# A change to a kernel

A Trainium2 kernel in raw Bass. Each change is traced through the code before it is run; then its result is given, and at the end why.

## The inputs

From the reference program:

~~~python
D_MODEL = 1024
BATCH = 1
SEQ = 512
DEPTH = 2
CONF_WIDTH = 512
CONF_KERNEL = 31
SC_WIDTH = 512
SC_KERNEL = 3
MLA_HEADS = 8
QK_NOPE = 64
QK_ROPE = 32
V_HEAD = 64
Q_LORA = 384
KV_LORA = 256
MLA_WIDTH = MLA_HEADS * V_HEAD
ROPE_THETA = 10000.0
Q_BLOCK = 128
N_BRANCH = 3
LN_EPS = 1e-5
RMS_EPS = 1e-6
DEEPNORM_ALPHA = (2 * DEPTH) ** 0.25
DEEPNORM_BETA = (8 * DEPTH) ** -0.25
ADA_SCALE = 0.5
IN_SIZES = (2 * CONF_WIDTH, CONF_WIDTH, 3 * SC_WIDTH, SC_WIDTH, Q_LORA, KV_LORA, QK_ROPE, MLA_WIDTH, N_BRANCH * D_MODEL)
D_IN = 2 * CONF_WIDTH + CONF_WIDTH + 3 * SC_WIDTH + SC_WIDTH + Q_LORA + KV_LORA + QK_ROPE + MLA_WIDTH + N_BRANCH * D_MODEL
CTX_LEN = 256
GRID_W = 64
N_MIXERS = 2
EXPAND = 2
D_INNER = EXPAND * D_MODEL
MLSTM_HEADS = 4
MLSTM_HEAD_DIM = D_INNER // MLSTM_HEADS
CHUNK = 64
CONV_K = 3
FOURIER_GROUPS = 8
FOURIER_GROUP_DIM = D_INNER // FOURIER_GROUPS
N_MLSTM_LAYERS = (DEPTH + 1) // 2
N_FOURIER_LAYERS = DEPTH // 2
EPS = 1e-6
H = MLSTM_HEADS
def setup_inputs(seed=0):
    out = dict(first_inputs(seed))
    for name, value in second_inputs(seed + 1).items():
        if name != "x":
            out[name + "_2"] = value
    return out
def setup_inputs(seed=0):
    import zlib
    import numpy as np
    out = dict(_drawn_inputs(seed))
    spreads = {}
    factors = {'b_ada': 8.0,
     'conv_a_w': 2.808,
     'conv_a_b': 8.0,
     'ln_a_g': 8.0,
     'ln_a_b': 8.0,
     'q_norm_g': 8.0,
     'kv_norm_g': 8.0,
     'w_uq': 8.0,
     'w_ukv': 4.372,
     'w_c_out': 4.558,
     'm_conv_b_2': 3.446,
     'm_b_i_2': 8.0}
    for name, (base, spread) in spreads.items():
        noise = np.random.default_rng([zlib.crc32(name.encode()), seed]).standard_normal(out[name].shape)
        drawn = base * np.exp(spread * noise) if base else spread * noise
        out[name] = __import__('jax').numpy.asarray(drawn.astype(out[name].dtype))
    for name, factor in factors.items():
        out[name] = (out[name] * factor).astype(out[name].dtype)
    return out
~~~

## The kernel

This version passes the check below. Parts that the changes do not touch are left out, as marked.

~~~python
from contextlib import ExitStack
import numpy as np
import concourse.bass as bass
from concourse import mybir
F32 = mybir.dt.float32
F32R = mybir.dt.float32r
I32 = mybir.dt.int32
ACT = mybir.ActivationFunctionType
ALU = mybir.AluOpType
AX = mybir.AxisListType.X
D = 1024
KT = D // 128
S = 512
L1 = 2
# ... lines 15 to 20 left out
LN_EPS, RMS_EPS = 1e-5, 1e-6
THETA = 10000.0
SM_SCALE = (NOPE + ROPE) ** -0.5
# ... lines 24 to 28 left out
MH = 4
# ... lines 30 to 35 left out
BLK = 1024
POOL_PIECE = 256
RING = 3
# ... lines 39 to 41 left out
ADA_PARTS = 3 * D // S
PER_LAYER = 87
PER_HEAD_A, PER_HEAD_B = 9, 12
BASE_A = L1 * PER_LAYER
# ... lines 46 to 68 left out
        self.n, self.at, self.known = 0, {}, known
# ... lines 70 to 76 left out
        assert label not in self.at, label
        self.at[label] = self.n
    def when(self, *label):
        return self.known[label] if self.known is not None else 1
def program(nc, io, known):
    ctx = ExitStack()
    with ctx:
        base = (nc.sbuf_base + 63) // 64 * 64
        names = [0]
        def at(offset, shape, dtype=F32):
            names[0] += 1
            return nc.alloc_sbuf_tensor_at(f"t{names[0]}_{offset}", list(shape), dtype, offset=base + offset)
        def sem(name):
            return ctx.enter_context(nc.semaphore(name))
        KB = 1024
        R_H, R_U, R_W = 0, 16 * KB, 48 * KB
        R_ADA, R_L, R_B = 84 * KB, 92 * KB, 122 * KB
        R_T, R_Q, R_V, R_C = 138 * KB, 148 * KB, 180 * KB, 196 * KB
        T = 2 * KB
        x = at(R_H, [128, KT, S])
        uH, uL = at(R_U, [128, KT, S], F32R), at(R_U + 16 * KB, [128, KT, S], F32R)
# ... lines 98 to 123 left out
        tmp = [at(R_T + T * i, [128, S]) for i in range(5)]
# ... lines 125 to 127 left out
        sq_t = (tmp[0], tmp[1], tmp[4])
# ... lines 129 to 135 left out
        ident, mask, ones = (at(R_C + T + 512 * i, [128, 128]) for i in range(3))
# ... lines 137 to 142 left out
        ada = at(o_small + 384, [128, 5, 3 * KT])
# ... lines 144 to 149 left out
        o_acc = o_small
        ada_acc = [at(R_ADA + 2 * T + T * k, [128, S]) for k in range(2)]
        ada_turned = at(o_acc, [128, S])
        ada_quarters = at(o_acc + T, [128, 14 * 16])
        fold = at(o_acc + T + 896, [128, 128])
        o_small += 2 * T
        assert base + o_small <= nc.sbuf_usable_end, o_small
        banks = [ctx.enter_context(nc.psum_tensor(f"bank{i}", [128, 512], F32)) for i in range(8)]
        x_park = nc.dram_tensor("x_park", [KT, 128, S], F32, kind="Internal").ap()
        pe_done, act_done, dve_done = sem("pe_done"), sem("act_done"), sem("dve_done")
# ... lines 160 to 162 left out
        shift_landed, scale_landed = ([[sem(f"{n}_landed{g}{half}") for half in range(2)] for g in range(4)] for n in ("shift", "scale"))
# ... lines 164 to 166 left out
        x_landed = [sem(f"x_landed{i}") for i in range(KT)]
        x_parked, x_front_back, x_back, out_stored = sem("x_parked"), sem("x_front_back"), sem("x_back"), sem("out_stored")
        cH2, cL2 = at(84 * KB, [128, KT, CTX], F32R), at(92 * KB, [128, KT, CTX], F32R)
# ... lines 170 to 176 stand in the diff
        xm_f = [at((166 + 3 * i) * KB, [128, SEQ]) for i in range(2)]
        gate_v = [at(172 * KB + 256 * i, [128, NC, 16]) for i in range(2)]
        gate_zero = at(172 * KB + 512, [32, 128])
# ... lines 180 to 198 left out
        g_G = at(o_acc, [128, SEQ])
# ... lines 200 to 241 left out
        PIECES = ((0, CTX), (CTX, CTX + S // 2), (CTX + S // 2, SEQ))
# ... lines 243 to 247 left out
        A_ORDER = [("gates", 0), *(("x", 0, c) for c in range(NC))]
# ... lines 249 to 258 left out
        AB = {key: BASE_A + i for i, key in enumerate(A_ORDER)}
# ... lines 260 to 271 left out
        FB = {key: BASE_F + i for i, key in enumerate(F_ORDER)}
# ... lines 273 to 280 left out
        W_BANK = (0, 1, 6, 7)
        def O_BANK(h): return 0 if h else 1
        def Z_BANK(h): return 1 if h else 0
# ... lines 284 to 290 stand in the diff
        def V(name, l=0, j=0, n=1):
            return vec[:, VEC[name, l] + j:VEC[name, l] + j + n]
        block = ctx.enter_context(nc.Block())
# ... lines 294 to 326 left out
        def _(sp):
            def first_block(b):
                sp.dma_start(raw_of(b)[:], io["blocks"][b]).then_inc(own_landed if b in own_raw else raw_landed[b % RING], 16)
            def first_shift(g, half):
                tiles = io["w_ada"][8 * (g // 2) + 4 * half:8 * (g // 2) + 4 * half + 4].rearrange("t p c -> p t c")
                sp.dma_start(ada_first[g][SHIFT][half][:], tiles[:, :, W_ADA * (g % 2):W_ADA * (g % 2 + 1)]).then_inc(shift_landed[g][half], 16)
            def first_x(j):
                sp.dma_start(x[:, j, :], io["x"][j]).then_inc(x_landed[j], 16)
            def first_scale(g, half):
                tiles = io["w_ada"][16 + 8 * (g // 2) + 4 * half:16 + 8 * (g // 2) + 4 * half + 4].rearrange("t p c -> p t c")
                sp.dma_start(ada_first[g][SCALE][half][:], tiles[:, :, W_ADA * (g % 2):W_ADA * (g % 2 + 1)]).then_inc(scale_landed[g][half], 16)
# ... lines 338 to 375 left out
            for l in range(L1):
                first, last = PER_LAYER * l, PER_LAYER * (l + 1)
# ... lines 378 to 393 left out
            for n, key in enumerate(F_ORDER):
# ... lines 395 to 398 left out
                else:
                    first, cols = B_FU(key[1]), slice(BLK // 2 * key[2], BLK // 2 * (key[2] + 1))
# ... lines 401 to 405 left out
        def _(pool):
# ... lines 407 to 420 left out
            def key_rope_low(b):
                pool.wait_ge(weights_hi, b + 1)
                high, raw = (w[:].rearrange("p (t c) -> p t c", c=128) for w in (hi_of(b), raw_of(b)))
                for t in (0, KT // 2):
                    tiles = slice(t, t + KT // 2)
# ... lines 426 to 436 left out
            first = B_UKV(0) // RING
            for l in range(L1):
# ... lines 439 to 450 left out
                first = B_UKV(l) // RING + 1
# ... lines 452 to 468 left out
        def _(act):
            split = [0]
            def split_to(n):
                while split[0] < min(n, NBLOCKS):
                    b = split[0]
                    if b in own_raw:
                        act.wait_ge(own_landed, 16)
                    elif b in FOLDED:
                        act.wait_ge(dve_done, Dn("folded", *FOLDED[b]))
                    elif b % RING == 0 and b:
                        act.wait_ge(raw_landed[0], 16 * (b // RING))
                    else:
                        act.wait_ge(raw_landed[b % RING], 16 * (b // RING + 1))
                    if b - RING in GATE_BLOCKS:
                        act.wait_ge(dve_done, Dn("gate_w", GATE_BLOCKS[b - RING]))
                    elif b >= 2 * RING:
                        act.wait_ge(pe_done, P("block", b - (2 * RING if b < 3 * RING else RING)))
                    if b in UKV_BLOCKS:
                        act.activation(w_hi[b % RING][:].rearrange("p (t h c) -> p t h c", t=2, h=HEADS),
                                       by_head(w_raw[b % RING]).rearrange("p h t c -> p t h c"), ACT.Copy).then_inc(weights_hi, 1)
                    else:
                        act.activation(hi_of(b)[:], raw_of(b)[:], ACT.Copy).then_inc(weights_hi, 1)
                    split[0] += 1
            def first_scale(half):
                tiles = io["w_ada"][16 + 4 * half:16 + 4 * half + 4].rearrange("t p c -> p t c")
# ... lines 494 to 514 left out
            def layer_out(l, j):
                act.wait_ge(dve_done, Dn(l, "x_norm", j))
                act.activation(x[:, j, :], x[:, j, :], ACT.Identity, bias=V("ln_b", l, j)).then_inc(act_done, a(l, "y", j))
# ... lines 518 to 529 left out
                    act.activation(tmp[j % n][:, 0:cols], tiles[:, j, :], ACT.Square).then_inc(act_done, a(*label, "sq", j))
# ... lines 531 to 536 left out
            def norm_std(cols, n, label, tmp=tmp, bank=3):
                act.wait_ge(pe_done, P(*label, "sq", n - 1))
                if cols == S:
                    cols = S // 4
                act.activation(tmp[2][:, 0:cols], banks[bank][:, 0:cols], ACT.Sqrt, bias=eps_rms[:], scale=1.0 / (128 * n))\
                    .then_inc(act_done, a(*label, "std"))
# ... lines 543 to 546 left out
            for l in range(L1):
# ... lines 548 to 615 left out
                def exp_unit():
# ... lines 617 to 625 left out
                    act.activation(prob[:, u % 2, 0:n], banks[3 + u % 2][:, 0:n], ACT.Exp, bias=nb[:, u % 2:u % 2 + 1],
                                   scale=SM_SCALE, accum_out=rs[:, u % 4:u % 4 + 1]).then_inc(act_done, a(l, "exp", u))
# ... lines 628 to 693 left out
                for j in range(NA):
                    def mid(j=j):
# ... lines 696 to 700 left out
                        act.activation(tmp[0][:], banks[j % 2][:], ACT.Tanh, scale=0.5).then_inc(act_done, a(l, "ag", j))
                        split_to(B_AG(l) + j + 1 + RING)
                    units(24 + j, mid)
                for j in range(NA):
                    def mid(j=j):
                        act.wait_ge(pe_done, P(l, "cg", j))
                        act.wait_ge(dve_done, Dn(l, "csilu", j - 1) if j else Dn(l, "ag", NA - 1))
                        act.activation(tmp[0][:], banks[j % 2][:], ACT.Tanh, scale=0.5).then_inc(act_done, a(l, "cg", j))
# ... lines 709 to 713 left out
                def c_high(j):
# ... lines 715 to 717 left out
                    act.activation(cH[:, j, :], c_silu[:, j, :], ACT.Copy, scale=0.5).then_inc(act_done, a(l, "cH", j))
# ... lines 719 to 729 left out
                for j in range(NA):
                    act.wait_ge(dve_done, Dn(l, "a_cent", j))
                    act.activation(a_sq_t[j], a_acc[:, j, :], ACT.Square).then_inc(act_done, a(l, "a_sq", j))
                o_pair(15)
                act.wait_ge(pe_done, P(l, "a_sq", NA - 1))
                act.activation(tmp[2][:, 0:128], banks[3][:, 0:128], ACT.Sqrt, bias=eps_ln[:], scale=1.0 / WA).then_inc(act_done, a(l, "a_std"))
# ... lines 736 to 739 left out
                for j in range(NA):
# ... lines 741 to 746 left out
                    act.activation(tmp[j % 2][:], a_acc[:, j, :], ACT.Tanh, scale=0.5).then_inc(act_done, a(l, "a_tanh", j))
                merge_gate(0, 2)
                for j in range(NA):
                    act.wait_ge(dve_done, Dn(l, "a_out", j))
                    act.activation(aH[:, j, :], a_acc[:, j, :], ACT.Copy, scale=0.25).then_inc(act_done, a(l, "aH", j))
# ... lines 752 to 757 left out
                for q in range(4):
# ... lines 759 to 764 left out
                    for n in range(6):
                        act.wait_ge(pe_done, P(l, "yb", 2 * q + n // 3, n % 3))
                        split_to(B_Y(l) + 9 * q + 6 + (n + 1) // 2 + RING)
                        if n >= 4:
# ... lines 769 to 771 left out
                            act.activation(mH[:, j, :], sig[3 * c][:], ACT.Copy, scale=0.5).then_inc(act_done, a(l, "mH", j))
                for j in range(KT):
# ... lines 774 to 779 left out
                    if l < L1 - 1:
# ... lines 781 to 787 left out
                    if j == 4:
                        norm_std(CTX, KT, ("nc",), ctx_tmp, 4)
                    if j in (5, 6):
                        for i in CONTEXT_PART[j]:
                            norm_high(cH2, i, CTX, ada[:, 3, i:i + 1], ("nc",), ctx_tmp)
                if l < L1 - 1:
                    root_ahead()
                for j in range(KT):
                    act.wait_ge(dve_done, Dn(l, "x_cent", j))
                    if j >= 3:
                        act.wait_ge(pe_done, P(l, "x_sq", j - 3))
                    act.activation(sq_t[j % 3][:], x[:, j, :], ACT.Square).then_inc(act_done, a(l, "x_sq", j))
                if l == L1 - 1:
                    for i in CONTEXT_PART[7]:
# ... lines 802 to 818 stand in the diff
                act.wait_ge(pe_done, P("xm", h, c))
                if n >= 2:
                    act.wait_ge(xm_parked[c % 2], 16 * (n // 2))
# ... lines 822 to 831 left out
                split_to(AB["x", h, c] + 1 + RING)
            def pads(h, c):
                n, b = NC * h + c, xm_f[c % 2]
                act.wait_ge(dve_done, Dn("conv", *divmod(n - 2, NC)) if n >= 2 else Dn("frames"))
# ... lines 836 to 838 left out
            def first_taps(c):
                acc, w = c_acc[c % 2], lambda k: V("m_conv_w", 0, 9 * c + k)
# ... lines 841 to 844 left out
                act.activation(acc[:, 0:CTX], line_pad[c % 2][:, 0:CTX], ACT.Identity, bias=V("m_conv_b", 0, c), scale=w(3)).then_inc(act_done, a())
                act.activation(acc[:, CTX:].rearrange("p (r w) -> p r w", w=GW), grid_pad[c % 2][:, 0:GR, 0:GW], ACT.Identity,
                               bias=V("m_conv_b", 0, c), scale=w(0)).then_inc(act_done, a("first_taps", c))
# ... lines 848 to 856 left out
            def last_input():
                def tanh(n):
                    lo, hi = PIECES[n]
                    act.activation(c_sig[:, lo:hi], c_acc[1][:, lo:hi], ACT.Tanh).then_inc(act_done, a("last_tanh", n))
                def high(n):
                    lo, hi = PIECES[n]
                    act.wait_ge(dve_done, Dn("last", n))
                    act.activation(xcH[:, 3, lo:hi], c_acc[1][:, lo:hi], ACT.Copy).then_inc(act_done, a("last_high", n))
# ... lines 865 to 999 left out
            for h in range(MH):
# ... lines 1001 to 1006 left out
                def weights_dir(i):
# ... lines 1008 to 1010 left out
                    for k in range(2):
                        bias = m_cols[:, i, k, 4 * k + h:4 * k + h + 1]
# ... lines 1013 to 1207 left out
        def _(dve):
            def wd(*label):
                dve.wait_ge(dve_done, Dn(*label) if label else cd.n)
            def wa(*label):
                dve.wait_ge(act_done, A(*label))
            def wp(*label):
                dve.wait_ge(pe_done, P(*label))
# ... lines 1215 to 1235 left out
            def ada_folded(row, bias, first, n, slot):
                for m in range(4):
                    part, at = slice(32 * m, 32 * (m + 1)), 16 * slot
                    dve.tensor_tensor(ada[part, row, first:first + n], banks[7][part, at + m:at + 4 * n:4],
                                      V("b_ada", bias, first, n)[part, :], ALU.add).then_inc(dve_done, d())
# ... lines 1241 to 1269 left out
            def scaled_vectors():
                for l in range(L1):
                    for name, n in (("conv_a_w", NA * TAPS_A), ("conv_b_w", NA * TAPS_B)):
                        dve.tensor_scalar(V(name, l, 0, n), V(name, l, 0, n), 0.5, None, ALU.mult).then_inc(dve_done, d())
                for name, n, by in (("m_conv_w", 16 * 9, 0.5), ("m_conv_b", 16, 0.5), ("m_skip", 16, 2.0)):
                    dve.tensor_scalar(V(name, 0, 0, n), V(name, 0, 0, n), by, None, ALU.mult).then_inc(dve_done, d())
# ... lines 1276 to 1294 left out
            def first_out(g):
# ... lines 1296 to 1298 left out
                shift, scale = (banks[7][:, at:at + 64:32] for at in (128, 192))
                dve.tensor_tensor(ada[:, 0, 2 * g:2 * g + 2], shift, V("b_ada", 0, 2 * g, 2), ALU.add).then_inc(dve_done, d())
                dve.tensor_tensor(scale1[:, 0, 2 * g:2 * g + 2], scale, scale1[:, 1, 2 * g:2 * g + 2], ALU.add).then_inc(dve_done, d("first_out", g))
            def first_low(j):
# ... lines 1303 to 1308 left out
                low(uL[:, j, :], tmp[U_TMP[j % 3]][:], uH[:, j, :], 0, "uL", j)
            dve.wait_ge(first_vec_landed, 16)
            dve.tensor_scalar(scale1[:, 1, :], V("b_ada", 0, KT, KT), 1.0, None, ALU.add).then_inc(dve_done, d())
# ... lines 1312 to 1316 left out
            def add_square(label, ring, total, j):
                n = len(ring)
                wa(*label, "sq", j)
                wd()
                dve.tensor_tensor(total[:], ring[0][:] if j == 1 else total[:], ring[j % n][:], ALU.add).then_inc(dve_done, d(*label, "added", j))
            def norm_scales(row, g):
                wd()
                dve.tensor_scalar(scale1[:, 0, :], ada[:, row, KT:2 * KT], 1.0, None, ALU.add).then_inc(dve_done, d())
                wd()
                dve.tensor_tensor(scale1[:, 1, :], scale1[:, 0, :], V("norm_g", 0, KT * g, KT), ALU.mult).then_inc(dve_done, d())
            def norm_recip(cols, label, tmp=tmp):
                wa(*label, "std")
                if cols == S:
                    dve.reciprocal(tmp[2][:, 0:S // 4], tmp[2][:, 0:S // 4]).then_inc(dve_done, d(*label, "rstd"))
                    wp(*label, "spread")
# ... lines 1332 to 1343 stand in the diff
                        wa(*ready(j))
                    dve.scalar_tensor_tensor(tmp[3 + j % 2][:, 0:cols], tiles[:, j, :], scale1[:, 1, j:j + 1],
                                             rstd[:] if rstd else tmp[2][:, 0:cols], ALU.mult, ALU.mult).then_inc(dve_done, d(*label, "scaled", j))
                    if j > js[0]:
# ... lines 1348 to 1354 stand in the diff
                gate = ada[:, l, 2 * KT:3 * KT]
                wd()
                dve.tensor_scalar(gate, gate, 1.0 / ALPHA, None, ALU.mult).then_inc(dve_done, d())
            def input_scales(l):
                wd()
                dve.tensor_scalar(scale1[:, 1, :], ada[:, l, KT:2 * KT], 1.0, None, ALU.add).then_inc(dve_done, d())
                wd()
                dve.tensor_tensor(scale1[:, 0, :], scale1[:, 1, :], V("ln_g", l - 1, 0, KT), ALU.mult).then_inc(dve_done, d())
                wd()
                dve.tensor_tensor(scale1[:, 1, :], scale1[:, 1, :], V("ln_b", l - 1, 0, KT), ALU.mult).then_inc(dve_done, d())
                wd()
                dve.tensor_tensor(scale1[:, 1, :], scale1[:, 1, :], ada[:, l, 0:KT], ALU.add).then_inc(dve_done, d(l, "input_scales"))
            def clear_gates():
# ... lines 1368 to 1375 stand in the diff
                cd.also("frames")
            def spread_gates(h):
                b = AB["gates", h]
                dve.wait_ge(weights_lo, b + 1)
                if h >= 2:
                    wp("gate_k", h - 2, NC - 1)
                wd()
                parts = [w[b % RING][:, 0:12 * 16].bitcast(F32).rearrange("p (t g) -> p t g", g=16) for w in (w_hi, w_lo)]
                for n, v in enumerate(parts):
                    for k in range(2):
                        o = 64 * n + 32 * k
                        dve.tensor_copy(gate_w[h % 2][:, :, o:o + 8], v[:, 0:2 * NC, 8 * k:8 * k + 8]).then_inc(dve_done, d())
                dve.tensor_tensor(gate_v[h % 2][:], parts[0][:, 2 * NC:, :], parts[1][:, 2 * NC:, :], ALU.add).then_inc(dve_done, d())
                cd.also("gate_w", h)
            for l in range(L1):
# ... lines 1391 to 1400 left out
                for j in range(KT + 1 if l else 0):
# ... lines 1402 to 1406 left out
                    if j:
                        wa(l, "uH", j - 1)
                        dve.scalar_tensor_tensor(uL[:, j - 1, :], tmp[U_TMP[(j - 1) % 3]][:], scale1[:, 1, j - 1:j], uH[:, j - 1, :].bitcast(F32),
                                                 ALU.add, ALU.subtract).then_inc(dve_done, d(l, "uL", j - 1))
# ... lines 1411 to 1415 left out
                dve.reciprocal(tmp[2][:, 0:128], tmp[2][:, 0:128]).then_inc(dve_done, d(l, "q", "rstd"))
# ... lines 1417 to 1437 left out
                dve.reciprocal(tmp[0][:], tmp[0][:]).then_inc(dve_done, d())
# ... lines 1439 to 1463 left out
                def max_unit():
# ... lines 1465 to 1473 left out
                    dve.tensor_reduce(mx[:, u % 2:u % 2 + 1], s[:, 0:(i + 1) * 128], AX, ALU.max).then_inc(dve_done, d())
# ... lines 1475 to 1477 left out
                def row_recip(u):
# ... lines 1479 to 1481 left out
                    dve.reciprocal(ri[:, u % 2:u % 2 + 1], rs[:, u % 4:u % 4 + 1]).then_inc(dve_done, d(l, "rsum", u))
# ... lines 1483 to 1570 left out
                dve.reciprocal(tmp[2][:, 0:128], tmp[2][:, 0:128]).then_inc(dve_done, d(l, "a", "rstd"))
# ... lines 1572 to 1613 left out
                if l + 1 < L1:
# ... lines 1615 to 1618 left out
                for j in range(KT):
                    if j == KT // 2:
                        dve.wait_ge(x_back, 16 * (KT // 2) * (l + 1))
                    wp(l, "wo", j)
                    held = x if j < KT // 2 else x_old
                    dve.scalar_tensor_tensor(x[:, j, :], banks[j % 2][:], ada[:, l, 2 * KT + j:2 * KT + j + 1], held[:, j, :], ALU.mult, ALU.add)\
                        .then_inc(dve_done, d(l, "r", j))
                    if 0 < j < KT - 1:
                        wd()
                        dve.tensor_tensor(tmp[3][:], x[:, 0, :] if j == 1 else tmp[3][:], x[:, j, :], ALU.add).then_inc(dve_done, d(l, "r_sum", j))
# ... lines 1629 to 1655 stand in the diff
                acc = c_acc[c % 2]
                grid = acc[:, CTX:].rearrange("p (r w) -> p r w", w=GW)
                line = acc[:, 0:CTX]
                n = NC * h + c
                on_act = h == 0 and c
                if on_act and first == 0:
                    wa("first_taps", c)
                elif n >= 2 and first == 0:
                    dve.wait_ge(xc_low, n - 1 if n < 5 else n - 2)
                    dve.wait_ge(xc_parked[c % 2], 16 * (n // 2))
                if first == 0 and not on_act:
# ... lines 1667 to 1672 left out
                for out, src, k in order[first:last]:
# ... lines 1674 to 1676 left out
                    if opens:
                        dve.tensor_scalar(out, src, w(k), bias, ALU.mult, ALU.add).then_inc(dve_done, d())
# ... lines 1679 to 1686 left out
            def last_piece(n):
                lo, hi = PIECES[n]
# ... lines 1689 to 1691 left out
            def last_low(n):
                lo, hi = PIECES[n]
# ... lines 1694 to 1711 left out
            for h in range(MH):
# ... lines 1713 to 1732 left out
                for e in range(NC):
                    latents, context = KEY_BANK[e % 2]
                    wa("kcH", h, e)
                    for k, (bank, lo, hi) in enumerate(((banks[latents], CTX, SEQ), (banks[context], 0, CTX))):
                        dve.scalar_tensor_tensor(kL[:, e, lo:hi], bank[:, 0:hi - lo], DH ** -0.5, kH[:, e, lo:hi].bitcast(F32),
                                                 ALU.mult, ALU.subtract).then_inc(dve_done, d("kL", h, e, k))
# ... lines 1739 to 1758 left out
            dve.scalar_tensor_tensor(g_lf[0:8, :], g_z[0:8, :], 0.0, g_e[0:8, :], ALU.min, ALU.subtract).then_inc(dve_done, d())
# ... lines 1760 to 1764 left out
            for k in range(2):
                for op, src, dst in ((ALU.add, g_lf, g_F[k]), (ALU.max, None, g_M[k])):
# ... lines 1767 to 1772 left out
                    last = 0.0
                    for s_v, o_v, one in zip(spans(k, src), spans(k, dst), (g_one[0:8, 0:CTX], g_one[0:8, CTX:])):
                        dve.tensor_tensor_scan(o_v, one, s_v, last, ALU.mult, op).then_inc(dve_done, d())
                        wd()
                        last = dst[0:8, CTX - 1:CTX] if k == 0 else dst[0:8, 0:1]
            cd.also("g_G")
            wp("cols")
            cols = banks[4][:, 0:128].rearrange("p (i k r) -> p i k r", i=4, k=4)
# ... lines 1781 to 1925 left out
            def fold_tokens(k):
                y, e, o, shift, n = y32[:, k, :], e_t[:, k, :], d_t[:, k, :], ada[:, 4, k:k + 1], S // 2
# ... lines 1928 to 1940 left out
            def turned_low(k):
                wa("eoH", k)
                cols = slice(128 * k, 128 * (k + 1))
# ... lines 1944 to 2053 left out
        def _(pe):
# ... lines 2055 to 2058 left out
            def w_at(b, s):
                h, lo = hi_of(b), lo_of(b)
# ... lines 2061 to 2090 left out
            def first_chunks(out, b, labels, ready, xh=uH, xl=uL):
                for k in range(KT):
                    pe.wait_ge(dve_done, ready(k))
# ... lines 2094 to 2101 left out
            def first_four(banks, labels):
                def step(k, n):
                    pe.wait_ge(dve_done, Dn(0, "uL", k))
# ... lines 2105 to 2131 left out
            def fold_quarters(l):
                pe.wait_ge(dve_done, Dn("ada_quarters", l))
                n = 16 * (11, 13)[l]
# ... lines 2135 to 2144 stand in the diff
                    row = ident[:, 32 * j:32 * j + 1].to_broadcast([128, 32])
                    for m in range(4):
                        mm = pe.matmul(bank[32 * m:32 * (m + 1), 128 * j:128 * (j + 1)], row, quarters[:, 0:128], start=True, stop=True)
                mm.then_inc(pe_done, p(*label, "spread"))
            def keep_busy(bank, n):
                for _ in range(n):
                    pe.matmul(banks[bank][:], ones[:], vec[:, 0:512], start=True, stop=True)
            def context_tile(c, ks):
                b = AB["x", 0, c]
                pe.wait_ge(weights_lo, b + 1)
                for k in ks:
                    pe.wait_ge(dve_done, Dn("nc", "uL", k))
                    product(banks[2 + c][:, 0:CTX], *w_at(b, k), cH2[:, k, :], cL2[:, k, :], k == 0, k == KT - 1)
            def norm_sums(js, cols, label, tmp=tmp, bank=3):
                for j in js:
                    pe.wait_ge(act_done, A(*label, "sq", j))
                    if tmp is sq_t:
                        sum_quarters(banks[bank], sq_t[j % 3], j == 0, j == KT - 1, (*label, "sq", j))
                        continue
                    tile = tmp[j % 2]
                    pe.matmul(banks[bank][:, 0:cols], ones[:], tile[:, 0:cols], start=(j == 0), stop=(j == KT - 1))\
                        .then_inc(pe_done, p(*label, "sq", j))
            def sums_of_two(label, total, square):
                pe.wait_ge(dve_done, Dn(*label, "added", KT - 2))
                sum_quarters(banks[3], total, True, False, (*label, "sq_first"))
                pe.wait_ge(act_done, A(*label, "sq", KT - 1))
# ... lines 2171 to 2192 left out
            for l in range(L1):
# ... lines 2194 to 2223 left out
                for h in range(1, HEADS):
# ... lines 2225 to 2227 left out
                    tiles = [(B_UQ(l) + (3 * h + k) // 8, (3 * h + k) % 8, qnH[:, k, :], qnL[:, k, :]) for k in range(3)]
# ... lines 2229 to 2351 left out
                merge(0, 1, lambda: spread(banks[3], tmp[2], (l, "a")))
# ... lines 2353 to 2371 left out
                            chunk(banks[2 + n % 5][:], [(b, 4 * half + i, xh[:, i, :], xl[:, i, :]) for i in range(NA)],
                                  (l, "yb", jj, k), (b,) if half else ())
                pe.wait_ge(act_done, A(l, "mg", KT - 1, 2))
# ... lines 2375 to 2380 stand in the diff
                pe.wait_ge(dve_done, Dn(l, "r_sum", KT - 2))
                sum_rows(banks[6], tmp[3][:], 2, 0, (l, "x_mean_first"))
                if l == L1 - 1:
                    context_tile(0, range(3))
# ... lines 2385 to 2395 stand in the diff
                    pe.wait_ge(*f)
                pe.wait_ge(weights_lo, b + 1)
                for n, s in enumerate(slots):
# ... lines 2399 to 2401 left out
                    first, last = n == 0, n == len(slots) - 1
                    product(banks[latents][:], wh, wl, *lat(n), first, last)
                    mm = product(banks[context][:, 0:CTX], wh, wl, *con(n), first, last)
# ... lines 2405 to 2407 left out
            def gate(kt, lat, con, label, free):
                for f in free:
                    pe.wait_ge(*f)
                h, last = label[1], label == ("gate_k", MH - 1, NC - 1)
                w = gate_w[h % 2][:, kt, :]
                for n in range(2):
                    pe.matmul(banks[7][0:GATE_ROWS, :], w, lat[n], start=False, stop=(last and n == 1))
                    mm = pe.matmul(banks[6][0:GATE_ROWS, 0:CTX], w, con[n], start=False, stop=(last and n == 1))
# ... lines 2416 to 2422 stand in the diff
                if h == 0:
                    free = [(act_done, A("xm", 0, 0))] if c == 3 else []
                elif h == 1 and c < 3:
# ... lines 2426 to 2434 left out
                pair(AB["x", h, c], range(KT), lambda k: (uH[:, k, :], uL[:, k, :]), lambda k: (cH2[:, k, :], cL2[:, k, :]),
                     X_BANK(h, c), ("xm", h, c), free, True, middle)
            def gate_x(h, c):
# ... lines 2438 to 2440 left out
                for bank, first, n in ((banks[7], CTX, S // 2), (banks[6], 0, CTX // 2)):
                    for half in range(2):
                        part = xm_f[c % 2][:, first + n * half:first + n * (half + 1)]
# ... lines 2444 to 2455 left out
            def projected(name, h, e, free):
                xcl = lambda k: (xcH[:, k, CTX:], xcL[:, k, CTX:])
# ... lines 2458 to 2473 stand in the diff
                for c in range(2):
                    mm = product(banks[c][:], *w_at(AB["x", 0, c], k), uH[:, k, :], uL[:, k, :], k == 0, k == KT - 1)
                    if k == KT - 1:
                        mm.then_inc(pe_done, p("xm", 0, c))
                        cp.also("block", AB["x", 0, c])
            for c in (2, 3):
                xm(0, c, None if c == 3 else lambda: gates_of_two(0, 0))
            for h in range(MH):
# ... lines 2482 to 2489 left out
                b = AB["q", h, 0]
# ... lines 2491 to 2561 left out
            mm.then_inc(pe_done, p("cols"))
# ... lines 2563 to 2847 left out
def second_blocks(g):
# ... lines 2849 to 2851 left out
    def gates(h):
# ... lines 2853 to 2900 left out
def layout(inputs):
# ... lines 2902 to 2905 left out
    ada = [w.reshape(KT, 128, ADA_PARTS, S).transpose(2, 0, 1, 3) for w in (*g["w_ada"], *g["w_ada_2"])]
    ada = np.concatenate([a.reshape(-1, 128, S) for a in (ada[0], np.stack([ada[1], ada[3]], axis=1), ada[2])])
# ... lines 2908 to 2920 left out
def kernel(**inputs):
# ... lines 2922 to 2924 left out
    def build(known):
        nc = bacc.Bacc("TRN2", target_bir_lowering=False, num_devices=1)
        io = {n: nc.dram_tensor(n, a.shape, mybir.dt.from_np(a.dtype), kind="ExternalInput").ap() for n, a in arrays.items()}
        io["out"] = nc.dram_tensor("out", (KT, 128, S), F32, kind="ExternalOutput").ap()
# ... lines 2929 to 2933 left out
~~~

## The check

Each version is built for the chip and then run in the instruction-level simulator with its race detector on. The run must end, and the outputs must be finite and agree with the reference within bounds. A version can fail by a data race, a semaphore race, a deadlock, NaN or inf, wrong values, a read of memory that it has not written, or a refusal by the build. The simulator fills memory that was never written with NaN and refuses most reads of bytes that still belong to an earlier tile.

## Change 1, to the kernel above

~~~diff
--- before.py
+++ after.py
@@ -170,7 +170,8 @@
         xcH, xcL = at(100 * KB, [128, NC, SEQ], F32R), at(112 * KB, [128, NC, SEQ], F32R)
         ctx_x = at(100 * KB, [128, KT, CTX])
         ctx_tmp = [at((108 + i) * KB, [128, CTX]) for i in range(5)]
-        n0_sq = [*sq_t, *(at((124 + 2 * i) * KB, [128, S]) for i in range(5))]
+        tilt_sum = at(114 * KB, [128, S])
+        ln_sq, ln_tilt, ln_b2, ln_parts = (at(o_acc + 32 * i, [128, KT]) for i in range(4))
         kH, kL = at(124 * KB, [128, NC, SEQ], F32R), at(136 * KB, [128, NC, SEQ], F32R)
         qH, qL = at(148 * KB, [128, NC, S], F32R), at(156 * KB, [128, NC, S], F32R)
         q_ctx = ((at(164 * KB, [128, CTX], F32R)[:], at(165 * KB, [128, CTX], F32R)[:]), (kH[:, NC - 1, 0:CTX], kL[:, NC - 1, 0:CTX]))
@@ -284,7 +285,9 @@
         GQ, GK = 0, NC
         GATE_BLOCKS = {AB["gates", h]: h for h in range(MH)}
         OUT_BANK = (7, 2)
+        SPREAD_BANK = (6, 4)
         CONTEXT_PART = {5: range(4), 6: range(4, 6), 7: range(6, KT)}
+        TILT_AT = {2: range(2), 3: range(2, 4), 4: range(4, 5), 5: range(5, 6), 6: range(6, 7)}
         cp, ca, cd = (Count(known and known[i]) for i in range(3))
         p, a, d = cp.mark, ca.mark, cd.mark
         P, A, Dn = cp.when, ca.when, cd.when
@@ -802,17 +805,15 @@
                         norm_high(cH2, i, CTX, ada[:, 3, i:i + 1], ("nc",), ctx_tmp)
                 act.wait_ge(pe_done, P(l, "x_sq", KT - 1))
                 act.activation(tmp[2][:, 0:128], banks[3 + l][:, 0:128], ACT.Sqrt, bias=eps_x[:], scale=1.0 / D).then_inc(act_done, a(l, "x_std"))
+            act.wait_ge(dve_done, Dn("n0", "sum"))
+            act.activation(tmp[2][:, 128:256], tmp[2][:, 128:256], ACT.Sqrt, bias=ln_parts[:, 1:2], scale=1.0 / D).then_inc(act_done, a("n0", "std"))
+            layer_out(L1 - 1, 0)
+            split_to(AB["gates", 0] + 1 + RING)
+            layer_out(L1 - 1, 1)
             for j in range(KT):
-                act.wait_ge(dve_done, Dn(L1 - 1, "x_norm", j))
-                act.activation(n0_sq[j][:], x[:, j, :], ACT.Square, bias=V("ln_b", L1 - 1, j)).then_inc(act_done, a("n0", "sq", j))
-            norm_std(S, KT, ("n0",), bank=5)
-            split_to(AB["gates", 0] + 1 + RING)
-            for j in range(KT // 2):
-                layer_out(L1 - 1, j)
-            for j in range(KT):
+                if j + 2 < KT:
+                    layer_out(L1 - 1, j + 2)
                 norm_high(uH, j, S, ada[:, 2, j:j + 1], ("n0",))
-                if j + KT // 2 < KT:
-                    layer_out(L1 - 1, j + KT // 2)
             def xm_out(h, c, middle=None):
                 n = NC * h + c
                 b, (latents, context) = xm_f[c % 2], X_BANK(h, c)
@@ -1332,12 +1333,14 @@
                     return
                 dve.reciprocal(tmp[2][:, 0:cols], tmp[2][:, 0:cols]).then_inc(dve_done, d())
                 wd()
-            def norm_parts(tiles, hi, lo, js, cols, shift, label, tmp=tmp, ready=None, rstd=None):
+            def norm_parts(tiles, hi, lo, js, cols, shift, label, tmp=tmp, ready=None, rstd=None, ahead=None):
                 def low_part(j):
                     wa(*label, "uH", j)
                     dve.scalar_tensor_tensor(lo[:, j, :], tmp[3 + j % 2][:, 0:cols], shift(j), hi[:, j, :].bitcast(F32),
                                              ALU.add, ALU.subtract).then_inc(dve_done, d(*label, "uL", j))
                 for j in js:
+                    if ahead:
+                        ahead(j)
                     if j >= 2:
                         wd(*label, "uL", j - 2)
                     if ready:
@@ -1348,7 +1351,7 @@
                         low_part(j - 1)
                 low_part(js[-1])
             def x_norm(l, j):
-                dve.scalar_tensor_tensor(x[:, j, :], x[:, j, :], V("ln_g", l, j), banks[6][:], ALU.mult, ALU.mult).then_inc(dve_done, d(l, "x_norm", j))
+                dve.scalar_tensor_tensor(x[:, j, :], x[:, j, :], V("ln_g", l, j), banks[SPREAD_BANK[l]][:], ALU.mult, ALU.mult).then_inc(dve_done, d(l, "x_norm", j))
             def context_parts(js):
                 norm_parts(ctx_x, cH2, cL2, js, CTX, lambda i: ada[:, 3, i:i + 1], ("nc",), ctx_tmp)
             def gate_over_alpha(l):
@@ -1368,8 +1371,36 @@
                 dve.memset(line_pad[0][:], 0.0).then_inc(dve_done, d())
                 for w in gate_w:
                     dve.memset(w[:].bitcast(F32), 0.0).then_inc(dve_done, d())
+            def ln_weights():
+                g, b = V("ln_g", L1 - 1, 0, KT), V("ln_b", L1 - 1, 0, KT)
+                dve.tensor_tensor(ln_sq[:], g, g, ALU.mult).then_inc(dve_done, d())
+                dve.scalar_tensor_tensor(ln_tilt[:], g, 2.0, b, ALU.mult, ALU.mult).then_inc(dve_done, d())
+                dve.tensor_tensor(ln_b2[:], b, b, ALU.mult).then_inc(dve_done, d())
+                wd()
+                for k, w in enumerate((ln_tilt, ln_b2)):
+                    dve.tensor_reduce(ln_parts[:, k:k + 1], w[:], AX, ALU.add).then_inc(dve_done, d("ln_parts", k))
+            def centre_tilt():
+                wp("ln_sums")
+                dve.tensor_scalar(ln_parts[:, 0:1], banks[5][:, 0:1], 1.0 / D, None, ALU.mult).then_inc(dve_done, d())
+                dve.tensor_scalar(ln_parts[:, 1:2], banks[5][:, 1:2], 1.0 / D, RMS_EPS, ALU.mult, ALU.add).then_inc(dve_done, d())
+                wd()
+                dve.tensor_scalar(ln_tilt[:], ln_tilt[:], ln_parts[:, 0:1], None, ALU.subtract).then_inc(dve_done, d("ln_tilt"))
+                wd()
+            def add_tilt(j):
+                if j == 0:
+                    dve.tensor_scalar(tilt_sum[:], x[:, 0, :], ln_tilt[:, 0:1], None, ALU.mult).then_inc(dve_done, d("tilt", 0))
+                    return
+                wd("tilt", j - 1)
+                dve.scalar_tensor_tensor(tilt_sum[:], x[:, j, :], ln_tilt[:, j:j + 1], tilt_sum[:], ALU.mult, ALU.add).then_inc(dve_done, d("tilt", j))
+            def square_of_norm():
+                r, t = tmp[2][:, 0:128], tmp[2][:, 128:256]
+                wd()
+                dve.tensor_tensor(t, banks[7][:, 0:128], r, ALU.mult).then_inc(dve_done, d())
+                wd()
+                dve.tensor_tensor(t, t, banks[5][:, 0:128], ALU.add).then_inc(dve_done, d())
+                wd()
+                dve.tensor_tensor(t, t, r, ALU.mult).then_inc(dve_done, d("n0", "sum"))
             def frames():
-                dve.memset(gate_zero[:], 0.0).then_inc(dve_done, d("gate_zero"))
                 dve.memset(line_pad[1][:], 0.0).then_inc(dve_done, d())
                 for pad in grid_pad:
                     dve.memset(pad[:], 0.0).then_inc(dve_done, d())
@@ -1629,27 +1660,46 @@
                     if l == L1 - 1 and j == 4:
                         norm_scales(3, 0)
                         norm_recip(CTX, ("nc",), ctx_tmp)
+                    if l == L1 - 1 and j == 0:
+                        ln_weights()
                     if l == L1 - 1 and j == 1:
                         clear_gates()
+                    if l == L1 - 1 and j in TILT_AT:
+                        if j == 2:
+                            centre_tilt()
+                        for i in TILT_AT[j]:
+                            wd(l, "r", i)
+                            add_tilt(i)
                     if l == L1 - 1 and j in (5, 6):
                         context_parts(CONTEXT_PART[j])
+                if l == L1 - 1:
+                    spread_gates(0)
                 wp(l, "x_mean")
                 for j in range(KT):
+                    if l == L1 - 1 and j == KT - 1:
+                        wp("tilt")
                     dve.scalar_tensor_tensor(x[:, j, :], banks[6][:], -1.0 / D, x[:, j, :], ALU.mult, ALU.add)\
                         .then_inc(dve_done, d(l, "x_cent", j))
                 if l == L1 - 1:
                     context_parts(CONTEXT_PART[7])
                 wa(l, "x_std")
                 dve.reciprocal(tmp[2][:, 0:128], tmp[2][:, 0:128]).then_inc(dve_done, d(l, "x", "rstd"))
-                if l == L1 - 1:
-                    frames()
-                wp(l, "x", "spread")
-            for j in range(KT):
-                x_norm(L1 - 1, j)
+                if l < L1 - 1:
+                    wp(l, "x", "spread")
+            def norms_ahead(j):
+                if j + 2 < KT:
+                    x_norm(L1 - 1, j + 2)
+            square_of_norm()
+            dve.memset(gate_zero[:], 0.0).then_inc(dve_done, d("gate_zero"))
             norm_scales(2, 0)
-            spread_gates(0)
-            norm_recip(S, ("n0",))
-            norm_parts(x, uH, uL, range(KT), S, lambda j: ada[:, 2, j:j + 1], ("n0",), ready=lambda j: (L1 - 1, "y", j), rstd=banks[5])
+            wa("n0", "std")
+            dve.reciprocal(tmp[2][:, 128:256], tmp[2][:, 128:256]).then_inc(dve_done, d("n0", "rstd"))
+            wp(L1 - 1, "x", "spread")
+            x_norm(L1 - 1, 0)
+            x_norm(L1 - 1, 1)
+            wp("n0", "spread")
+            norm_parts(x, uH, uL, range(KT), S, lambda j: ada[:, 2, j:j + 1], ("n0",), ready=lambda j: (L1 - 1, "y", j), rstd=banks[5], ahead=norms_ahead)
+            frames()
             def conv(h, c, first=0, last=12):
                 w = lambda k: V("m_conv_w", 0, 9 * (NC * h + c) + k)
                 bias = V("m_conv_b", 0, NC * h + c)
@@ -2135,10 +2185,11 @@
                 pe.matmul(banks[7][:, 0:n], fold[:], ada_quarters[:, 0:n], start=True, stop=True).then_inc(ada_taken, 1)
             def sum_rows(bank, tile, n, j, label):
                 pe.matmul(bank[:], ones[:], tile, start=(j == 0), stop=(j == n - 1)).then_inc(pe_done, p(*label))
-            def sum_quarters(bank, tile, first, last, label):
+            def sum_quarters(bank, tile, first, last, label, weight=ones[:, 0:32]):
                 for j in range(4):
-                    mm = pe.matmul(bank[32 * j:32 * j + 32, 0:128], ones[:, 0:32], tile[:, 128 * j:128 * (j + 1)], start=first, stop=last)
-                mm.then_inc(pe_done, p(*label))
+                    mm = pe.matmul(bank[32 * j:32 * j + 32, 0:128], weight, tile[:, 128 * j:128 * (j + 1)], start=first, stop=last)
+                if label:
+                    mm.then_inc(pe_done, p(*label))
             def spread(bank, quarters, label):
                 pe.wait_ge(dve_done, Dn(*label, "rstd"))
                 for j in range(4):
@@ -2375,6 +2426,10 @@
                 first_chunks(banks[0:2], B_O(l), [(l, "wo", j) for j in range(2)], lambda k: Dn(l, "mL", k), mH, mL)
                 for j in range(2, KT):
                     pe.wait_ge(dve_done, Dn(l, "r", j - 2))
+                    if l == L1 - 1 and j == 2:
+                        for k in range(2):
+                            pe.wait_ge(dve_done, Dn("ln_parts", k))
+                        pe.matmul(banks[5][:, 0:2], ones[:], ln_parts[:, 0:2], start=True, stop=True).then_inc(pe_done, p("ln_sums"))
                     chunk(banks[j % 2][:], [(B_O(l) + j, k, mH[:, k, :], mL[:, k, :]) for k in range(KT)], (l, "wo", j), (B_O(l) + j,))
                     if l == L1 - 1 and 2 <= j <= 4:
                         norm_sums(range(3 * j - 6, min(3 * j - 3, KT)), CTX, ("nc",), ctx_tmp, 4)
@@ -2385,11 +2440,15 @@
                 pe.wait_ge(dve_done, Dn(l, "r", KT - 1))
                 sum_rows(banks[6], x[:, KT - 1, :], 2, 1, (l, "x_mean"))
                 if l == L1 - 1:
-                    context_tile(0, range(3, 6))
-                    context_tile(1, range(1))
+                    pe.wait_ge(dve_done, Dn("tilt", KT - 2))
+                    sum_quarters(banks[5], tilt_sum, True, False, None)
+                    sum_quarters(banks[5], x[:, KT - 1, :], False, True, ("tilt",), ln_tilt[:, KT - 1:KT].to_broadcast([128, 32]))
+                    context_tile(0, range(3, 4))
                 for j in range(KT):
                     pe.wait_ge(act_done, A(l, "x_sq", j))
-                    sum_quarters(banks[3 + l], sq_t[j % 3], j == 0, j == KT - 1, (l, "x_sq", j))
+                    sum_quarters(banks[3 + l], sq_t[j % 3], j == 0, j == KT - 1, (l, "x_sq", j) if l < L1 - 1 else None)
+                    if l == L1 - 1:
+                        sum_quarters(banks[7], sq_t[j % 3], j == 0, j == KT - 1, (l, "x_sq", j), ln_sq[:, j:j + 1].to_broadcast([128, 32]))
             def pair(b, slots, lat, con, bank_pair, label, free, end, middle=None):
                 latents, context = bank_pair
                 for f in free:
@@ -2416,7 +2475,6 @@
                 mm.then_inc(pe_done, p(*label))
             def start_gates():
                 pe.wait_ge(dve_done, Dn("gate_zero"))
-                pe.wait_ge(dve_done, Dn(L1 - 1, "x_norm", KT - 1))
                 pe.matmul(banks[7][:], gate_zero[:], vec[0:32, 0:512], start=True, stop=False)
                 pe.matmul(banks[6][:, 0:CTX], gate_zero[:], vec[0:32, 0:CTX], start=True, stop=False)
             def xm(h, c, middle=None):
@@ -2458,16 +2516,11 @@
                 xcc = lambda k: (xcH[:, k, 0:CTX], xcL[:, k, 0:CTX])
                 pair(AB[name, h, e // 2], [4 * (e % 2) + k for k in range(NC)], xcl, xcc, QUERY_BANK[e] if name == "q" else KEY_BANK[e % 2],
                      (name, h, e), free, e % 2 == 1)
-            context_tile(1, range(1, 6))
-            spread(banks[6], tmp[2], (L1 - 1, "x"))
-            context_tile(0, range(6, KT))
-            context_tile(1, range(6, KT))
-            for j in range(KT):
-                pe.wait_ge(act_done, A("n0", "sq", j))
-                sum_quarters(banks[5], n0_sq[j], j == 0, j == KT - 1, ("n0", "sq", j))
-            keep_busy(7, 1)
-            spread(banks[5], tmp[2], ("n0",))
-            keep_busy(7, 1)
+            context_tile(0, range(4, 8))
+            spread(banks[4], tmp[2], (L1 - 1, "x"))
+            context_tile(1, range(0, 4))
+            spread(banks[5], tmp[2][:, 128:256], ("n0",))
+            context_tile(1, range(4, KT))
             start_gates()
             for k in range(KT):
                 pe.wait_ge(dve_done, Dn("n0", "uL", k))
~~~

### Trace

1. Hunks in order.
- Buffers: `n0_sq` goes. `tilt_sum` arrives at 114 KB (2 KB), and `ln_sq, ln_tilt, ln_b2, ln_parts` at `o_acc` + 0/32/64/96, each [128, 8] F32 = 32 B.
- Constants: `SPREAD_BANK` (6, 4) and `TILT_AT`.
- ACT tail: eight `n0 sq` squares go; one Sqrt on `tmp[2][:, 128:256]` arrives; `layer_out` runs two tiles ahead of `norm_high`.
- DVE helpers: `ahead` in `norm_parts`; `x_norm` reads bank 4 for layer 1; `ln_weights`, `centre_tilt`, `add_tilt`, `square_of_norm` are new; the `gate_zero` memset leaves `frames`.
- DVE order: `ln_weights`, `centre_tilt` and `add_tilt` enter the `wo` loop, `spread_gates(0)` moves before `x_mean`, and `frames` moves after `norm_parts`.
- PE: `sum_quarters` gains a weight and an optional label. New are `ln_sums` (bank 5), `tilt` (bank 5) and weighted squares (bank 7). `start_gates` loses its `x_norm` wait; context tiles are regrouped; `keep_busy` goes.

2. Is the algebra right? With y = g·xc·r + b, Σy² = r²Σg²xc² + rΣ2gb·xc + Σb². Bank 7 takes `sq_t` weighted by `ln_sq`, the first sum. Σ2gb·xc equals Σ(t − mean t)·x over 1024 rows, with t = 2gb. `centre_tilt` subtracts `banks[5][:, 0:1] / D`, that mean. `add_tilt` uses x before centring, as the identity allows. `square_of_norm` forms (S1·r + S2)·r; Sqrt applies scale 1/D and bias Σb²/D + RMS_EPS. It matches.

3. Are all eight tiles in the tilt? `TILT_AT` gives 0,1 at j=2; 2,3 at j=3; then 4, 5, 6. Tile 7 enters by the PE matmul on `x[:, KT - 1, :]` weighted by `ln_tilt[:, 7:8]`. DVE must not centre tile 7 first: `wp("tilt")` at j == 7 precedes that `x_cent`. Tiles 0–6 are read by DVE before PE's wait on `Dn("tilt", 6)` and `Dn(l, "r", 7)`, hence before `x_mean` and centring.

4. `ln_weights` at j=0: three products, `wd()`, two reduces. PE at j=2 waits for both `ln_parts` marks, then issues `ln_sums` before chunk `wo 2`. DVE at j=2 waits `wo 2`, then `ln_sums`. No cycle. `centre_tilt` writes `ln_parts` columns 0 and 1 after the matmul read them, then `wd()` precedes the scalar-pointer read. The Trainium skill's Vector engine page warns that a same-engine pointer scalar is read stale without a semaphore; this `wd()` supplies it. The later `wd()` covers `ln_tilt` for `add_tilt`, and `wd("tilt", j - 1)` covers the running sum.

5. Bank 5: is `ln_sums` overwritten before DVE reads it? The next writes come after `Dn("tilt", 6)`, beyond `centre_tilt`. Each quadrant's start=True matmul is followed by one start=False matmul on the same quadrant and columns, so clears stay per bank × quadrant as the PSUM page states. DVE reads it in `square_of_norm` after `wp("tilt")`. `spread(banks[5], ...)` waits for `n0 rstd`, later still.

6. Banks 4 and 7. For l=1 the unlabelled bank 4 sum comes first, then the bank 7 sum carries `(l, "x_sq", j)`. Thus the sq_t reuse wait `P(l, "x_sq", j - 3)` covers both readers; with three tiles j=3 waits for j=0. ACT's `x_std` waits for j=7, and DVE's `wa(l, "x_std")` inherits it for bank 7. `spread(banks[4])` waits for `rstd`, hence after ACT's Sqrt read bank 4. Each `square_of_norm` operation has at most one PSUM input.

7. `start_gates` lost the wait on `x_norm 7`. Bank 6 is last read by `x_cent`, since layer 1's `x_norm` now reads bank 4. Bank 7 is last read in `square_of_norm`, whose second operation waits on it through `wd()`. The `gate_zero` memset is later in DVE's count, and PE waits on that mark. Closed for both banks.

8. `spread_gates(0)` is earlier: can it stall? Block 174 must be lowered. The unchanged `context_tile(0, range(3))` waits for weights_lo ≥ 176 before PE issues `x_mean`, so in the passing order 175, and 174 before it, finished without DVE passing `x_mean`. DVE had only its waits up to `r 7` behind it, as now. Block 177's split waits for `gate_w 0`, available sooner. `gate_v[0]` at 172 KB is written after `wp(l, "wo", 7)`, so mH/mL reads have ended; `gate_w` was already cleared at j=1.

9. The lookahead. DVE does `x_norm 0`, `1`; iteration j does `x_norm(j+2)`, waits for y j, scales, then low j−1. ACT does y0, y1; iteration j does y(j+2), then uH j. At j=0 DVE needs y0, already issued; ACT needs `x_norm 2`, issued first. At j=3, `x_norm 5` lets y5 through, uH 3 needs scaled 3, and DVE's low 2 needs uH 2 from ACT iteration 2. At j=6 and 7 both conditions skip. The queues advance.

10. Removed waits. `norm_scales(2, 0)` writes `scale1` with no `wd()` before `norm_parts`; `wp("n0", "spread")` rests on `Dn("n0", "rstd")`, a later count, which orders it. `x_norm 0` rewrites x after ACT's squares, ordered by `wa(l, "x_std")`. `tmp[3]` and `tmp[4]` were read by PE for `x_mean_first` and x_sq, both complete.

11. PE's order: `context_tile(0, 4..7)` needs nc uL 7, which `context_parts(CONTEXT_PART[7])` issues before `wa(l, "x_std")`. The two tiles cover 0–2, 3, 4–7 and 0–3, 4–7, each k once. `tmp[2][:, 128:256]` is disjoint from the bytes being spread.

12. `frames` later: ACT's `pads` waits on `Dn("frames")` for n < 2, and `cd.also("frames")` still closes that function. Banks 4 and 5 may be reused only after uL 7, which follows `x_norm 7` and scaled 7.

13. Earlier holders of 114–116 KB and last readers of `ada_turned` at `o_acc` are in left-out lines. Later, `xcL` overwrites `tilt_sum` in a phase beyond the `tilt` wait. `ln_*` end with x_sq 7, the n0 Sqrt and the tilt product, before the much later `g_G`.

14. Operands: [128, 1] broadcast to 32 as an F32 stationary operand has the form of `ident...to_broadcast`; outputs start at partitions 0, 32, 64, 96. Legal.

15. Weighing: no printed line yields a fault. The riskiest new access is the clearing of bank 7 by `start_gates`, closed by `pe.wait_ge(dve_done, Dn("gate_zero"))`; the residual risk is the unseen former use of 114 KB. The forecast is a pass.

Verdict before the run: it passes the check (chance of passing: 85 in 100).

### Result

The version passed the check. It also gave the right result on a Trainium2 chip.

## Why change 1 passed

A near version deadlocked:

~~~text
DeadlockException: Deadlock detected!
simulate(): machine quiescent with 67 timeline(s) still parked — deadlock:
  core 0 I-1250: parked on SemWait { wait: SyncWait { sync_type: semaphore, id: 103, ant_name: Some("weights_hi"), wait_mode: sem_ge_imm, wait_value: Some(178), wait_reg: None }, receive_overhead_ns: 35 }
  core 0 I-15868: parked on SemWait { wait: SyncWait { sync_type: semaphore, id: 102, ant_name: Some("dve_done"), wait_mode: sem_ge_imm, wait_value: Some(1066), wait_reg: None }, receive_overhead_ns: 29 }
[cut]
~~~

From that version to this one:

~~~diff
--- before.py
+++ after.py
@@ -1673,4 +1673,6 @@
                     if l == L1 - 1 and j in (5, 6):
                         context_parts(CONTEXT_PART[j])
+                if l == L1 - 1:
+                    spread_gates(0)
                 wp(l, "x_mean")
                 for j in range(KT):
@@ -1699,5 +1701,4 @@
             norm_parts(x, uH, uL, range(KT), S, lambda j: ada[:, 2, j:j + 1], ("n0",), ready=lambda j: (L1 - 1, "y", j), rstd=banks[5], ahead=norms_ahead)
             frames()
-            spread_gates(0)
             def conv(h, c, first=0, last=12):
                 w = lambda k: V("m_conv_w", 0, 9 * (NC * h + c) + k)
~~~

The change is most exposed where ACT meets the gate weights. After `layer_out(L1 - 1, 0)`, ACT runs `split_to(AB["gates", 0] + 1 + RING)`. `BASE_A` is 2 × 87 = 174, so this splits up to block 177. For block 177, `b - RING` is 174, a gate block, and ACT runs `act.wait_ge(dve_done, Dn("gate_w", 0))` before it issues `layer_out(L1 - 1, 1)`.

In the near version DVE marked `gate_w` 0 only after `norm_parts` and `frames()`. But `norm_parts` waits for `(L1 - 1, "y", 1)`, which ACT had not issued. Each queue is in order, so neither moves. The message fits: `weights_hi` stuck below 178 means that block 177's high part was never made. The waiter on it is likely Pool, and the `dve_done` wait for 1066 is likely PE's wait for `n0` `uL` 0; the message names no engine.

The passing version runs `spread_gates(0)` before `wp(l, "x_mean")`, before any DVE wait on a `y` of the last layer. Its own wait, `weights_lo` ≥ 175, needs nothing that DVE does later. The kernel before the change was protected because `spread_gates(0)` stood ahead of `norm_recip` and `norm_parts`. The rule, that an in-order engine must not wait on work queued behind its partner's wait when that wait needs a mark that the engine posts only later, follows from the code and the message.

The trace in hindsight. The forecast was right. Step 8 decided it: it asked whether the moved `spread_gates(0)` can stall, recounted 174, 176 and 177 correctly, and noted that the split of 177 waits for `gate_w` 0.

Step 9 is incomplete in "ACT does y0, y1": the split of blocks up to 177 stands between y0 and y1. That is the edge that closed the near version's cycle, and the lookahead check left it out. Step 15 named bank 7's clearing as the riskiest access, though the near run points to this wait.

Step 8's claim about mH/mL and 172 KB rested on placements left out. Step 13's doubts about 114 KB and `o_acc` rested on left-out lines too; the passing run with the race detector settles them for the simulator, and the chip result was right.

To carry over. When a change interleaves one engine's outputs with a block split that waits on another engine, list every wait between consecutive outputs and check that the other engine posts each mark before its own first wait on the later outputs.
